# A change to a kernel

A Trainium2 kernel in Tile. Each change is traced through the code before it is run; then its result is given, and at the end why.

## The inputs

From the reference program:

~~~python
D_MODEL = 1024
BATCH = 1
SEQ = 1024
DEPTH = 1
ATT_HEADS = 8
ATT_KV_HEADS = 2
ATT_HEAD_DIM = 64
ATT_GROUP = ATT_HEADS // ATT_KV_HEADS
WINDOW = 128
ATT_BLOCK = 128
RET_HEADS = 4
RET_KEY_DIM = 128
RET_VAL_DIM = 256
RET_CHUNK = 128
D_FF = -(-8 * D_MODEL // (3 * 256)) * 256
EPS = 1e-6
ATT_Q_W = ATT_HEADS * ATT_HEAD_DIM
ATT_KV_W = ATT_KV_HEADS * ATT_HEAD_DIM
RET_QK_W = RET_HEADS * RET_KEY_DIM
RET_V_W = RET_HEADS * RET_VAL_DIM
IN_WIDTHS = (ATT_Q_W, ATT_KV_W, ATT_KV_W, RET_QK_W, RET_QK_W, RET_V_W, RET_V_W, D_MODEL, D_MODEL)
D_IN = sum(IN_WIDTHS)
HEAD_DIM = 64
D_MIX = D_MODEL
D_ATTN = D_MIX // 2
D_SGU = D_MIX - D_ATTN
N_ATTN_HEADS = D_ATTN // HEAD_DIM
N_SGU_GROUPS = D_SGU // HEAD_DIM
SGU_GROUP_DIM = D_SGU // N_SGU_GROUPS
D_IN_PROJ = 3 * D_ATTN + 2 * D_SGU
DILATED_BRANCHES = ((128, 1), (512, 4), (2048, 16))
SGU_CHUNK = 128
D_FF_2 = 4 * D_MODEL
N_REL_BUCKETS = 32
REL_MAX_DISTANCE = 1024
RMS_EPS = 1e-6
LN_EPS = 1e-5
NEG_INF = -1e30
def setup_inputs(seed=0):
    out = dict(first_inputs(seed))
    for name, value in second_inputs(seed + 1).items():
        if name != "x":
            out[name + "_2"] = value
    return out
def setup_inputs(seed=0):
    import zlib
    import numpy as np
    out = dict(_drawn_inputs(seed))
    spreads = {}
    factors = {'norm_mix': 2.763,
     'att_sinks': 28.688,
     'ret_gn_gain': 6.773,
     'norm_ffn': 3.451,
     'sgu_ln_b_2': 5.431}
    for name, (base, spread) in spreads.items():
        noise = np.random.default_rng([zlib.crc32(name.encode()), seed]).standard_normal(out[name].shape)
        drawn = base * np.exp(spread * noise) if base else spread * noise
        out[name] = __import__('jax').numpy.asarray(drawn.astype(out[name].dtype))
    for name, factor in factors.items():
        out[name] = (out[name] * factor).astype(out[name].dtype)
    return out
~~~

## The kernel

This version passes the check below. Parts that the changes do not touch are left out, as marked.

~~~python
from collections import deque
from contextlib import ExitStack
import numpy as np
import concourse.bass as bass
import concourse.tile as tile
from concourse import mybir
from concourse._compat import with_exitstack
F32 = mybir.dt.float32
F32R = mybir.dt.float32r
AF = mybir.ActivationFunctionType
ALU = mybir.AluOpType
PSUM = bass.MemoryType.PSUM
DRAM = bass.MemoryType.DRAM
P = 128
D = 1024
SEQ = 1024
NT = SEQ // P
# ... lines 18 to 22 left out
O_AQ, O_AK, O_AV, O_RQ, O_RK, O_RV, O_RG, O_GA, O_GR = 0, 512, 640, 768, 1280, 1792, 2816, 3840, 4864
RET_LOG_G = np.log(1.0 - np.exp2(-5.0 - np.arange(4, dtype=np.float64)))
ORD_S, ORD_M, ORD_V = (1, 2, 5, 6, 3, 7, 4), (1, 5, 6, 3, 2, 7, 4), (2, 1, 5, 6, 3, 7, 4)
# ... lines 26 to 28 left out
def _constants():
    c = {}
    ident = np.eye(P, dtype=np.float32)
    j = np.arange(P)[:, None].astype(np.float64)
    i = np.arange(P)[None, :].astype(np.float64)
    dect, dq = [], []
# ... lines 35 to 38 left out
    dk = np.exp(RET_LOG_G[None, :] * (127.0 - j)) * 128.0 ** -0.5
# ... lines 40 to 70 left out
class Act:
# ... lines 72 to 74 left out
        self.missing = set()
# ... lines 76 to 81 left out
        if (kp, half) not in self.t:
# ... lines 83 to 87 left out
    def half(self, kt, half):
        self.ensure(range(4 * half, 4 * half + 4))
        h, l = self.t[(kt // 2, half)]
        return h[:, kt % 2, :], l[:, kt % 2, :]
# ... lines 92 to 96 left out
class Rows:
    def __init__(self, k):
        self.k = k
        self.xn, self.rows, self.done, self.first, self.keep = {}, {}, set(), [], {}
    def turn(self, t):
        k, nc = self.k, self.k.nc
        while t not in self.xn:
            k.pump(None if k.act else 1)
        z, th, o = self.xn.pop(t), t // 4, (t % 4) * P
        if t % 4 == 0:
            for kt in range(0, 8, 2):
                self.rows[kt, th] = k.S("zr", [P, 2, 512])
            if th == 0:
                self.first = [(k.S("zh", [P, 2, 512], F32R), k.S("zl", [P, 2, 512], F32R)) for _ in range(2)]
        for q in range(2):
            tp = k.PT("tp")
            for s in range(4):
                nc.tensor.transpose(tp[:, s, :], z[:, (4 * q + s) * P : (4 * q + s + 1) * P], k.ident)
            src = [tp[:, 2 * e : 2 * e + 2, :] for e in range(2)]
            first = [[x[:, :, o : o + P] for x in y] for y in self.first] if q == 1 and th == 0 else []
            for e, (hi, lo) in enumerate(first):
                nc.scalar.copy(hi, src[e])
            for e in range(2):
                (nc.vector.tensor_copy if e else nc.scalar.copy)(self.rows[4 * q + 2 * e, th][:, :, o : o + P], src[e])
# ... lines 121 to 137 stand in the diff
    def ensure(self, tiles):
        super().ensure([x for t in tiles for x in (t, ("s", t))])
class Kern:
    NS = 43
    def __init__(self, ctx, tc, a):
        self.tc, self.nc, self.a = tc, tc.nc, a
        self.cp = ctx.enter_context(tc.tile_pool(name="cp", bufs=1))
        self.sp = ctx.enter_context(tc.tile_pool(name="sp", bufs=self.NS))
        self.rp = ctx.enter_context(tc.tile_pool(name="rp", bufs=2))
        self.hp = ctx.enter_context(tc.tile_pool(name="hp", bufs=6))
        self.mp = ctx.enter_context(tc.tile_pool(name="mp", bufs=24))
        self.pm = ctx.enter_context(tc.tile_pool(name="pm", bufs=4, space=PSUM))
        self.pt = ctx.enter_context(tc.tile_pool(name="pt", bufs=3, space=PSUM))
        self.pv = ctx.enter_context(tc.tile_pool(name="pv", bufs=1, space=PSUM))
        self.dp = ctx.enter_context(tc.tile_pool(name="dp", bufs=1, space=DRAM))
        self.n = 0
        self.pend, self.act = deque(), []
        self.parts, self.own_load = {}, {}
        self.chunks, self.pieces = [], []
# ... lines 157 to 159 left out
        self.ahead, self.cap = 1, 10 ** 9
# ... lines 161 to 163 left out
        self.new = 1
# ... lines 165 to 168 left out
    def S(self, name, shape=(P, 1024), dt=F32):
        return self.sp.tile(list(shape), dt, tag="s", name=self.nm(name))
    def H(self, name, shape=(P, 512), dt=F32):
        return self.hp.tile(list(shape), dt, tag="h", name=self.nm(name))
    def M(self, name, n):
        return self.mp.tile([P, 8], F32, tag="m", name=self.nm(name))[:, :n]
    def PM(self, name):
        return self.pm.tile([P, 512], F32, tag="mm", name=self.nm(name))
# ... lines 177 to 179 left out
        return self.pt.tile([P, 4, P], F32, tag="tp", name=self.nm(name))
    def PV(self, name):
        return self.pv.tile([P, 512], F32, tag="pv", name=self.nm(name))
    def pump(self, new=None):
        old = list(self.act)
        if self.oldest:
            for g in old:
                self._step(g)
            old = []
        for _ in range(self.new if new is None else new):
            if not self.pend or len(self.act) >= self.most:
                break
            g = self.pend.popleft()
            self.act.append(g)
            self._step(g)
        for g in reversed(old):
            self._step(g)
# ... lines 197 to 201 left out
    def drain(self, new=None):
        while self.pend or self.act:
            self.pump(new)
    def add_chunk(self, loads):
        self.chunks.append({"loads": loads, "left": 0})
        return len(self.chunks) - 1
    def add_piece(self, key, ck, shape, src):
        def emit(r):
            hi = self.S("wh", shape, F32R)
            lo = self.S("wl", shape, F32R)
            self.split(*src(hi, lo, r), late=True)
            return hi, lo
        self.add_emit(key, ck, emit)
# ... lines 215 to 218 left out
    def split(self, hi, lo, s, late=False):
# ... lines 220 to 227 left out
    def flush(self, n=None):
        n = len(self.late) if n is None else n
        ops, self.late = self.late[:n], self.late[n:]
        for op in ops:
            op()
    def load_raw(self, upto):
        while self.raw_next < len(self.chunks) and self.raw_next <= upto and self.raw_live < 2:
            ck = self.raw_next
# ... lines 236 to 241 left out
    def split_next(self):
        key, ck, emit = self.pieces[self.n_split]
# ... lines 244 to 257 left out
    def tick(self):
        n = len(self.late)
        for _ in range(2):
            if self.n_split < min(self.cap, len(self.pieces)) and self.n_split - self.n_used < self.ahead:
                self.split_next()
        self.flush(n)
    def get(self, key):
        while key not in self.ready:
            self.flush()
            self.split_next()
        if key in self.open:
            self.flush()
        self.n_used += 1
        return self.ready.pop(key)
# ... lines 272 to 287 stand in the diff
        for u, key in enumerate(keys):
            def src(hi, lo, r, u=u):
                return hi, lo, r[:, : nkt * ncol].rearrange("p (k c) -> p k c", k=nkt)[:, u * n : (u + 1) * n, :]
            self.add_piece(key, ck, [P, n, ncol], src)
    def s_chunks(self, specs):
        emits = []
        for name, w, ca, cb, *halves in specs:
            if halves:
                ck = self.add_chunk([
                    ((lambda r, s=s: r.rearrange("p (k s c) -> p k s c", k=8, s=2)[:, :, s, :]),
                     w[:, c0 : c0 + P].rearrange("(k p) c -> p k c", p=P)) for s, c0 in enumerate((ca, cb))])
                view = lambda r: r.rearrange("p (k s j c) -> p k j s c", k=8, s=2, j=2)
            elif cb == ca + P:
                ck = self.add_chunk([self.w_cols(w, 0, 8, ca, 256)])
                view = lambda r: r.rearrange("p (k s c) -> p k s c", k=8, s=2)
            else:
                ck = self.add_chunk([
# ... lines 305 to 308 left out
        def put(i, n):
            ck, e = emits[i]
# ... lines 311 to 349 left out
    def d_chunks(self, w, k0, m, key, order, cols=(0, 512), n=512, late=False):
# ... lines 351 to 354 left out
        ck = {(kh, ch): self.add_chunk([self.w_cols(w[ch], k0 + m * kh, m, cols[ch], n)])
              for kh, ch in ((0, 0), (0, 1), (1, 1), (1, 0))[: 3 if apart else 4]}
        at = {1: (0, 0), 3: (1, 1), 7: (0, 1), 2: (1, 0)}
# ... lines 358 to 372 left out
        def piece(p, j):
# ... lines 374 to 383 left out
            def emit(r):
# ... lines 385 to 397 left out
                lo = self.S("wl", shape, F32R)
# ... lines 399 to 405 left out
                elif not apart and p == 2:
                    sub(tmp[j], src, tmp[j])
                if p == 4:
                    (own if apart else tmp).pop(j)
                return hi, lo
            self.add_emit(f"{key}:{p}_{j}", ck[at[p]] if p in at else None, emit)
        for p in order:
            for j in range(nj):
                piece(p, j)
    def s_group(self, ps, w, ops, first):
        nc = self.nc
        hi, lo = w
        for i, (xh, xl) in enumerate(ops):
# ... lines 419 to 427 stand in the diff
            c = self.PM("c")
            self.s_group(c, w, op(2), True)
            t = self.S("p25", [P, 2, 512])
            nc.scalar.copy(t[:, 0, :], c)
            self.tick()
            saved[i] = [t, None]
            self.pump()
        def hoist5(i):
            n = pairs[i][0]
            w = self.get(f"{n}:5")
            b = self.PM("b")
            self.s_group(b, w, op(5), True)
            nc.scalar.copy(saved[i][0][:, 1, :], b)
# ... lines 441 to 445 left out
        for i, (n, ev) in enumerate(pairs):
# ... lines 447 to 474 left out
            else:
# ... lines 476 to 482 left out
                ev(1, 1, a, t25[:, 1, :])
                ev(1, 0, a, p4)
                self.tick()
                self.pump()
    def t_group(self, ps, w, X, half, kts, cs=0):
        nc = self.nc
        hi, lo = w
        n = len(kts)
        for i, kt in enumerate(kts):
            xh, xl = X.half(kt, half)
            wh, wl = hi[:, kt, cs : cs + P], lo[:, kt, cs : cs + P]
            nc.tensor.matmul(ps, wh, xh, start=(kt == 0), stop=False, skip_group_check=True)
            nc.tensor.matmul(ps, wh, xl, start=False, stop=False, skip_group_check=True)
# ... lines 496 to 508 stand in the diff
        for i, (kt, wh, wl) in enumerate(ws):
            xh, xl = X.tok(kt, t)
            nc.tensor.matmul(ps, xh, wh, start=(i == 0), stop=False)
            nc.tensor.matmul(ps, xh, wl, start=False, stop=False)
            nc.tensor.matmul(ps, xl, wh, start=False, stop=(i == n - 1))
            if n == 8 and i == 3 and self.mid_pump:
                self.pump()
                if mid is not None:
                    mid()
    def rstd(self, ssq, n, scale, eps):
        nc = self.nc
        v, w = self.M("rv", n), self.M("rw", n)
        nc.gpsimd.tensor_scalar(v, ssq, scale, eps, op0=ALU.mult, op1=ALU.add)
# ... lines 522 to 524 left out
    def norm_rows(self, xt, t, g_bc, done):
# ... lines 526 to 530 left out
        nc.vector.scalar_tensor_tensor(xn, xt, r, g_bc, op0=ALU.mult, op1=ALU.mult)
# ... lines 532 to 536 left out
    def plan(self):
        a = self.a
        w_in = a["w_in"][0]
        def m_full(w, c0, key):
            for c in range(2):
                self.m_chunk(w, 4 * c, 4, c0, 512, [f"{key}_{2 * c}", f"{key}_{2 * c + 1}"])
# ... lines 543 to 552 stand in the diff
            for j in range(2):
                v = wao[256 * j : 256 * j + 256, 512 * c : 512 * c + 512].rearrange("(k p) c -> p k c", p=64)
                loads.append((lambda r, j=j: r[64 * j : 64 * j + 64].rearrange("p (k c) -> p k c", k=4), v))
            ck = self.add_chunk(loads)
            for u in range(2):
                def src(hi, lo, r, u=u):
                    return hi, lo, r.rearrange("p (k c) -> p k c", k=4)[:, :, u * 256 : u * 256 + 256]
                self.add_piece(f"ao{2 * c + u}", ck, [P, 4, 256], src)
        self.d_chunks(a["w_ret_o"][0], 0, 4, "ro", ORD_S)
        self.d_chunks(a["w_out"][0], 0, 4, "wo", ORD_S)
        self.d_chunks((a["w_gate"][0], a["w_up"][0]), 0, 4, "gu", ORD_V, (0, 0))
# ... lines 564 to 583 left out
    def run(self):
        nc, a = self.nc, self.a
        self.plan()
        dp = self.dp
        self.ident = self.cp.tile([P, P], F32, name="ident")
        self.mhalf = self.cp.tile([P, 8], F32, name="mhalf")
        nc.vector.memset(self.mhalf, -0.5)
        X = Rows(self)
# ... lines 592 to 603 left out
        self.new = 0
# ... lines 605 to 612 left out
        rv_d = dp.tile([SEQ, 1024], F32, name="rv_d")
        turns = {(2, 0): (1, 2), (2, 1): (3,), (2, 3): (4,), (1, 0): (5,), (1, 1): (6,), (1, 2): (7,)}
        def rv_evac(p, s, ps):
            th, ch = self.OUT[p]
            t = 4 * th + s
            for i in turns.get((p, s), ()):
                X.turn(i)
            if p == 2:
                self.pump(1)
            if (p, s) == (5, 0):
                self.small_columns()
            if p == 4:
                self.ahead = 3
            if p in (2, 5, 6):
                nc.scalar.copy(self.part(p, s), ps)
                return
            f = self.H("vt")
            if p == 4:
                nc.scalar.copy(f, ps)
# ... lines 632 to 646 stand in the diff
        nc, a = self.nc, self.a
        self.gnr = self.cp.tile([16, P], F32, name="gnr")
        for r, n, key in ((0, 8, "ret_gn_gain"), (8, 4, "sgu_ln_g_2"), (12, 4, "sgu_ln_b_2")):
            nc.sync.dma_start(self.gnr[r : r + n, :], a[key][0].rearrange("(r c) -> r c", c=P))
        self.sink = self.cp.tile([P, 8], F32, name="sink")
        nc.sync.dma_start(self.sink, a["att_sinks"][0].partition_broadcast(P))
    def small_columns(self):
        nc, a = self.nc, self.a
        self.nsink = self.cp.tile([P, 8], F32, name="nsink")
        nc.vector.tensor_scalar(self.nsink, self.sink, -1.0, None, op0=ALU.mult)
        gcol = self.cp.tile([P, 16], F32, name="gcol")
        tp = self.PT("tp")
        nc.tensor.transpose(tp[:, 0, 0:16], self.gnr, self.ident[0:16, 0:16])
# ... lines 660 to 662 left out
    def block1(self, X):
        nc, a, dp = self.nc, self.a, self.dp
        gate_d = {k: [dp.tile([P, 1024], F32, name=f"{k}_d{i}") for i in range(8)] for k in ("RG", "GA", "GR")}
        rg_d, ga_d, gr_d = (gate_d[k] for k in ("RG", "GA", "GR"))
        def gate_ev(k, i):
            def ev(th, c, ps, add):
                src, f = ps, None
                if add is not None:
                    src = f = self.H("f")
                    nc.vector.tensor_tensor(f, ps, add, ALU.add)
                g = self.H("g") if k == "RG" or f is None else f
                nc.scalar.activation(g, src, AF.Tanh, scale=0.5)
                if k == "RG":
                    nc.vector.scalar_tensor_tensor(g, g, 1.0, src, op0=ALU.add, op1=ALU.mult)
# ... lines 677 to 693 stand in the diff
            f = self.H("f")
            nc.vector.tensor_tensor(f, ps, add, ALU.add)
            return f
        aq = [None] * 4
        def aq_ev(u):
            puts = {}
            def ev(th, c, ps, add):
                t = 2 * u + c
                if t not in puts:
                    aq[t], puts[t] = self.query_operand()
                puts[t](th, total(ps, add))
                if u == 1:
                    nc.sync.dma_start(aq_d[t, th], aq[t].pop(th).bitcast(F32))
            return ev
        kv = {}
        def ak_ev(th, c, ps, add):
            if not kv:
                kv["k"], kv["put"] = self.key_operand()
                kv["v"] = self.S("avt")
            if c == 0:
                kv["put"](th, total(ps, add))
            else:
# ... lines 716 to 725 stand in the diff
            for h in range(2):
                tp = self.PT("tp")
                for s in range(4):
                    t = 4 * h + s
                    nc.tensor.transpose(tp[:, s, :], avt[:, t * P : t * P + P], self.ident)
                nc.vector.tensor_copy(av[:, 512 * h : 512 * h + 512], tp.rearrange("p a b -> p (a b)"))
# ... lines 732 to 791 stand in the diff
        while self.a_done < 2:
            self.a_split(True)
        self.ahead = 2
        for i in range(8, 16, 2):
            for th in range(2):
                rows[i, th] = self.S("mg", [P, 2, 512])
        gates = deque()
        def gate_load():
            if finals:
                i, th = finals.popleft()
                t, sl = self.S("gm", [P, 2, 512]), slice(512 * th, 512 * th + 512)
                nc.sync.dma_start(t[:, 0, :], gr_d[i][:, sl])
                nc.sync.dma_start(t[:, 1, :], m_d[i][:, sl])
# ... lines 805 to 830 left out
        def wo_evac(p, s, ps):
            th, ch = self.OUT[p]
            t = 4 * th + s
            sl = res[t][:, 512 * ch : 512 * ch + 512]
# ... lines 835 to 840 left out
        self.ahead = 2
        self.d_run("wo", 8, 4, ORD_S, wo_evac)
        self.ffn1(X2, x1_d)
    def ffn1(self, X, x1_d):
        nc, a, dp = self.nc, self.a, self.dp
        mid_d = dp.tile([DFF // P, P, 1024], F32, name="mid_d")
        sg = {}
# ... lines 848 to 868 left out
        self.ahead, self.a_ahead = 2, 4
        self.d_run("gu", "gu", 4, ORD_V, gu_evac, feat=True, keep=X.keep)
        sg.clear()
        def gate_ev(i):
            def ev(th, c, ps, add):
                t = self.S("sg", [P, 2, 512]) if (i + c, 1 - th) not in sg else sg[i + c, 1 - th][1]
                sl = t[:, th, :]
                sg[i + c, th] = (sl, t)
                src = ps
                if add is not None:
                    nc.vector.tensor_tensor(sl, ps, add, ALU.add)
                    src = sl
                nc.scalar.activation(sl, src, AF.Silu)
            return ev
        def up_ev(i):
            def ev(th, c, ps, add):
                sl, t = sg[i + c, th]
                f = self.H("f")
                src = ps
                if add is not None:
                    nc.vector.tensor_tensor(f, ps, add, ALU.add)
                    src = f
                nc.vector.tensor_tensor(f, sl, src, ALU.mult)
                nc.sync.dma_start(mid_d[i + c][:, 512 * th : 512 * th + 512], f)
                sg[i + c, th] = None
                if sg.get((i + c, 1 - th), 0) is None:
                    del sg[i + c, 0], sg[i + c, 1]
            return ev
        pairs = []
        for i in range(4, DFF // P, 2):
            pairs += [(f"G{i}", gate_ev(i)), (f"U{i}", up_ev(i))]
# ... lines 900 to 911 stand in the diff
        for t in range(NT):
            res.append(self.S("x1"))
            nc.sync.dma_start(res[t], x1_d[t])
        Z = Rows(self)
        for ci, (k0, m) in enumerate(self.dchunks):
# ... lines 917 to 920 left out
            def evac(p, s, ps):
                th, ch = self.OUT[p]
                t = 4 * th + s
                sl = res[t][:, 512 * ch : 512 * ch + 512]
                nc.vector.tensor_tensor(sl, ps, sl, ALU.add)
                if last:
                    if p == 2 and s == 0:
                        self.pend.append(self.sgu_tables())
                    if p in (2, 4):
                        self.pend.append(self.final_chain(res[t], t, gf, gm, x2_d[t], Z.xn))
                    if p == 4 and s > 1:
                        Z.turn(s - 2)
                elif p in (7, 4):
                    self.a_load()
# ... lines 935 to 940 left out
    def d_queue(self, mid_d, chunks):
        self.mid_d, self.mid_rows, self.a_ready = mid_d, {}, {}
        self.a_todo = deque((c, k0, m, kept, p, j) for c, k0, m, o, kept in chunks for p in o for j in range((m + 1) // 2))
        self.a_rows = deque((k0 + m * kh + 2 * j, min(2, m - 2 * j), th) for c, k0, m, o, kept in chunks
                            for kh, th in ((0, 0), (0, 1), (1, 1), (1, 0)) for j in range((m + 1) // 2))
        self.a_tmp, self.a_done, self.a_used, self.a_ahead = {}, 0, 0, 4
        self.a_ok = lambda c, p: True
        self.a_given = None
    def a_load(self, n=1):
        for _ in range(n):
# ... lines 951 to 954 left out
    def a_split(self, force=False, s=0):
        if not self.a_todo:
            return
        c, k0, m, kept, p, j = self.a_todo[0]
# ... lines 959 to 963 left out
        while not self.a_ok(c, p) or any(q[x] not in self.mid_rows for x in need):
# ... lines 965 to 970 left out
        hi, lo = self.S("midh", [P, n, 512], F32R), self.S("midl", [P, n, 512], F32R)
# ... lines 972 to 989 left out
        self.split(hi, lo, y, late=True)
        if not kept and p in (7, 4):
            for y in need:
                del self.mid_rows[q[y]]
        self.a_ready[c, p, j] = hi, lo
    def part(self, p, s):
        th, ch = self.OUT[p]
# ... lines 997 to 1004 left out
        for _ in range(2):
# ... lines 1006 to 1009 left out
    def d_run(self, key, c, m, order, evac, feat=False, n=512, keep=None):
# ... lines 1011 to 1013 left out
        keep = {} if keep is None else keep
# ... lines 1015 to 1060 left out
    def query_operand(self):
        nc = self.nc
        q = {}
        def put(h, ps):
# ... lines 1065 to 1068 left out
            for s in range(2):
                pr, po = slice(64 * s, 64 * s + 64), slice(64 - 64 * s, 128 - 64 * s)
                nc.vector.tensor_tensor(t[po, s, :], ps[pr, :], t[pr, s, :].bitcast(F32), ALU.subtract)
        return q, put
    def key_operand(self):
        nc = self.nc
        k = [self.S("kst", dt=F32R) for _ in range(3)]
        def put(h, ps):
            sl = slice(512 * h, 512 * h + 512)
# ... lines 1078 to 1080 left out
            for s in range(2):
                pr, po = slice(64 * s, 64 * s + 64), slice(64 - 64 * s, 128 - 64 * s)
# ... lines 1083 to 1089 left out
        th = q0 // 512
# ... lines 1091 to 1099 left out
    def att1_quad(self, n, u, aq, ak, av, att):
        nc = self.nc
        nk = P if n == 0 else 2 * P
        nh = nk // P
# ... lines 1104 to 1109 left out
        for s in range(2):
            for j in range(2):
                h, x = 4 * s + 2 * u + j, 2 * s + j
                nc.vector.tensor_tensor_reduce(
                    out=z[:, x, :nk], in0=sc[s][:, 256 * j : 256 * j + nk], in1=self.alibi[h][:, c0:], scale=-0.125,
                    scalar=self.nsink[:, h : h + 1], op0=ALU.add, op1=ALU.min, accum_out=nm[:, x : x + 1])
                nc.scalar.activation(z[:, x, :nk], z[:, x, :nk], AF.Exp, bias=nm[:, x : x + 1], scale=-1.0,
# ... lines 1117 to 1121 left out
        nc.vector.tensor_tensor(den, den, es, ALU.add)
        nc.vector.reciprocal(den, den)
        pT = self.S("pT", [P, 8, P])
        for s in range(2):
            tp = self.PT("tp")
# ... lines 1127 to 1137 stand in the diff
            for j in range(2):
                x = 2 * s + j
                for e in range(nh):
                    kb = n - nh + 1 + e
                    nc.tensor.matmul(pv[:, 64 * x : 64 * x + 64], pT[:, x * nh + e, :],
                                     av[:, kb * P + 64 * s : kb * P + 64 * s + 64], start=(e == 0), stop=(e == nh - 1))
        at = self.H("at", [P, 2, 2, 64])
        nc.vector.tensor_tensor(
            at.rearrange("p j s d -> p s j d"), pv[:, 0:256].rearrange("p (s j d) -> p s j d", s=2, j=2),
            den.rearrange("p (s j) -> p s j", s=2)[:, :, :, None].to_broadcast([P, 2, 2, 64]), ALU.mult)
        yield
        tp = self.PM("tq").rearrange("p (a b) -> p a b", b=P)
        for j in range(2):
            nc.tensor.transpose(tp[:, j, :], at[:, j].rearrange("p s d -> p (s d)"), self.ident)
        hi, lo = att.pair(u, n // 4)
        att.missing.discard(2 * n + u)
# ... lines 1154 to 1170 stand in the diff
                    t, self.rv_d[512 * b : 512 * b + 512, 256 * h : 256 * h + 256].rearrange("(t p) c -> p t c", p=P))
# ... lines 1172 to 1177 stand in the diff
            nc.tensor.matmul(tp[:, 0, :], kT[:, cs], qd[:, cs], start=True, stop=True)
            if c < 7:
                nc.tensor.transpose(tp[:, 1, :], kT[:, cs], self.ident)
# ... lines 1181 to 1187 stand in the diff
            if c == 0:
                st["mv"] = self.mp.tile([P, 8, 2], F32, tag="mv", name=self.nm("mv"), bufs=4)
            ps = self.PS("po")
            po, kv = ps[:, 0:256], ps[:, 256:512]
            nc.tensor.matmul(po, sd[:, 0, :], vc, start=True, stop=(c == 0))
            if c > 0:
                nc.tensor.matmul(po, qd[:, cs], st["S"], start=False, stop=True)
            if c < 7:
                nc.tensor.matmul(kv, sd[:, 1, :], vc, start=True, stop=True)
                new = self.hp.tile([P, 256], F32, tag="st", name=self.nm("st"), bufs=4)
                if c == 0:
                    nc.vector.tensor_copy(new, kv)
                else:
                    nc.vector.scalar_tensor_tensor(new, st["S"], gc, kv, op0=ALU.mult, op1=ALU.add)
                st["S"] = new
            o = st["o"][c // 4][:, c % 4, :]
            nc.scalar.copy(o, po)
            bs = self.M("bs", 6)
# ... lines 1206 to 1219 stand in the diff
                if c % 4 == 3:
                    yield
            for half in range(2):
                for f in range(2):
                    tp = self.PT("tp")
                    for s in range(4):
                        nc.tensor.transpose(tp[:, s, :], st["o"][half][:, s, f * P : f * P + P], self.ident)
                    sl = slice(512 * half, 512 * half + 512)
                    nc.vector.scalar_tensor_tensor(
                        rows[2 * h, half][:, f, :], tp.rearrange("p a b -> p (a b)"), self.gn2[:, 2 * h + f : 2 * h + f + 1],
# ... lines 1230 to 1236 stand in the diff
        nc.sync.dma_start(rb, a["rel_bias_2"])
        oh = self.S("oh", [32, L_BIAS])
        nc.sync.dma_start(oh, a["c_onehot"])
        rw = self.S("rw", [8, L_BIAS])
        nc.sync.dma_start(rw, a["c_row"].partition_broadcast(8))
        R = self.S("R", [8, L_BIAS])
        for lo, hi in ((0, L_CLS), (L_CLS, L_BIAS)):
            ps = self.PS("bias")
            nc.tensor.matmul(ps[0:8, : hi - lo], rb, oh[:, lo:hi], start=True, stop=True)
            nc.vector.scalar_tensor_tensor(R[:, lo:hi], ps[0:8, : hi - lo], 8.0, rw[:, lo:hi], op0=ALU.mult, op1=ALU.add)
        d1 = dp.tile([8, L_BIAS], F32, name="bias_d1")
        nc.sync.dma_start(d1, R)
        d2 = dp.tile([8, P, L_BIAS], F32, name="bias_d2")
        nc.sync.dma_start(d2, bass.AP(tensor=d1.tensor, offset=d1.offset, ap=[[L_BIAS, 8], [0, P], [1, L_BIAS]]))
        self.bias_d = d2
    def bias_load(self, off, n, name, heads=range(8)):
        d2 = self.bias_d
        per = 1024 // n
        tiles = []
# ... lines 1256 to 1263 left out
    def block2(self, Z, x2_d):
        nc, a, dp = self.nc, self.a, self.dp
        wsT, bT = self.sgu
        pieces = self.pieces8
# ... lines 1268 to 1271 left out
        self.ahead, self.a_ahead = 2, 4
# ... lines 1273 to 1326 left out
        self.ahead = 3
# ... lines 1328 to 1333 left out
        vc, cb = [], []
# ... lines 1335 to 1339 left out
        self.cap = next(i for i, p in enumerate(self.pieces) if p[0].startswith("wp0"))
# ... lines 1341 to 1365 left out
        self.ahead = 3
        self.d_run("qk", "qk", 4, ORD_V, qk_evac, feat=True, keep=Z.keep)
        Z.keep.clear()
        self.ahead, self.cap = 0, 10 ** 9
        cb += self.bias_load(0, 384, "cb", range(4, 8))
        MX = MixAct(self, "mx", 8)
        MX.expect(range(NT))
        MX.expect(("s", t) for t in range(NT))
        vb = [self.S("vb", [P, 2, 512]) for _ in range(5)]
        for m in range(9):
            lo, hi = max(0, P * m - 64), min(SEQ, P * m + 64)
# ... lines 1377 to 1382 left out
        def wp_group(t, ch, wl):
# ... lines 1384 to 1389 left out
            sl = ys[t][:, 512 * ch : 512 * ch + 512]
# ... lines 1391 to 1417 left out
        self.ahead = 2
# ... lines 1419 to 1456 left out
    def ffn2(self, X, x3_d, turned):
        nc, a, dp = self.nc, self.a, self.dp
# ... lines 1459 to 1468 left out
        def ff_evac(p, s, ps):
            th, ch = self.OUT[p]
            if p == 2 and 1 <= s <= NT - turned:
                X.turn(turned + s - 1)
            if p in (2, 5, 6):
                nc.scalar.copy(self.part(p, s), ps)
            else:
                relu2(4 * ch + s, th, ps, self.part(p, s) if p != 4 else None)
        X.queue("ff", ORD_V)
        self.ahead, self.a_ahead = 2, 4
        self.d_run("ff", "ff", 4, ORD_V, ff_evac, feat=True, keep=X.keep)
# ... lines 1480 to 1491 stand in the diff
            if last:
                gpo = self.bcast("gpo2", a["g_post_ffn_2"][0])
            sq, yg, xs = {}, {}, {}
            def evac(p, s, ps):
                th, ch = self.OUT[p]
                t = 4 * th + s
                sl = ys[t][:, 512 * ch : 512 * ch + 512]
                if ci == 0 and p in (ORD_M[0], 5, 6, 4):
                    nc.scalar.copy(sl, ps)
                else:
                    nc.vector.tensor_tensor(sl, ps, sl, ALU.add)
                if p in (7, 4) and not last:
                    self.a_load()
                if last and p in (3, 7):
                    xs[t] = self.S("x3")
                    nc.sync.dma_start(xs[t], x3_d[t])
                    sq[t] = q = self.M("osq", 2)
                    nc.scalar.activation(self.H("junk"), sl, AF.Square, accum_out=q[:, 0:1])
                    nc.gpsimd.tensor_scalar(q[:, 0:1], q[:, 0:1], 1.0 / D, EPS, op0=ALU.mult, op1=ALU.add)
                    yg[t] = self.S("yg")
                    nc.gpsimd.tensor_tensor(yg[t][:, 512 * ch : 512 * ch + 512], sl, gpo[:, 512 * ch : 512 * ch + 512], ALU.mult)
                if last and p in (2, 4):
                    nc.scalar.activation(self.H("junk"), sl, AF.Square, accum_out=sq[t][:, 1:2])
                    nc.vector.tensor_tensor(yg[t][:, 512 * ch : 512 * ch + 512], sl, gpo[:, 512 * ch : 512 * ch + 512], ALU.mult)
                    self.pend.append(self.out_chain(yg.pop(t), xs.pop(t), t, sq[t]))
            self.d_run(f"e{k0}", k0, m, ORD_M, evac)
        self.drain()
    def out_chain(self, yg, xt, t, sq):
        nc = self.nc
        r = yield from self.rstd(sq[:, 1:2], 1, 1.0 / D, sq[:, 0:1])
        for ch in range(2):
            sl = slice(512 * ch, 512 * ch + 512)
# ... lines 1524 to 1529 left out
    def sgu_tables(self):
# ... lines 1531 to 1540 left out
        for q in range(2):
            tp = self.PT("tp")
# ... lines 1543 to 1546 left out
        ps = self.PT("sgu")
# ... lines 1548 to 1563 left out
        ps = self.PT("sgu")
# ... lines 1565 to 1571 left out
    def sgu_in(self, half, sgu_d, MX):
        def load(i):
            r = self.H("sgr")
            self.nc.sync.dma_start(r, sgu_d[i][:, 512 * half : 512 * half + 512])
            return r
        nxt = load(0)
        yield
        for i in range(4):
            r, nxt = nxt, (load(i + 1) if i < 3 else None)
            yield
            hi, lo = MX.pair(2 + i // 2, half)
# ... lines 1583 to 1586 left out
    def dil_quad(self, kind, where, u, qs, ks, vt, bias, cls_d, MX=None):
# ... lines 1588 to 1593 left out
        else:
            n = where
            lo, hi = max(0, P * n - 64), min(SEQ, P * n + 192)
# ... lines 1597 to 1617 left out
        pT = self.S("pT", [P, 8, P])
# ... lines 1619 to 1664 left out
        tp = self.PM("tq").rearrange("p (a b) -> p a b", b=P)
        for j in range(2):
            nc.tensor.transpose(tp[:, j, :], co[:, P * j : P * j + P], self.ident)
        hi, lo = (z[:, :, (n % 4) * P : (n % 4) * P + P] for z in MX.pair(u, n // 4))
# ... lines 1669 to 1695 left out
~~~

## The check

Each version is built for the chip and then run in the instruction-level simulator with its race detector on. The run must end, and the outputs must be finite and agree with the reference within bounds. A version can fail by a data race, a semaphore race, a deadlock, NaN or inf, wrong values, a read of memory that it has not written, or a refusal by the build. The simulator fills memory that was never written with NaN and refuses most reads of bytes that still belong to an earlier tile. Tile gives a tile its slot at its first write; tiles of one tag take their slots in the order in which the code first writes them, while other ready work may be reordered; a deadlock over slots is found when the kernel is built.

## Change 1, to the kernel above

~~~diff
--- before.py
+++ after.py
@@ -121,17 +121,14 @@
             for e, (hi, lo) in enumerate(first):
                 nc.vector.tensor_tensor(lo, src[e], hi.bitcast(F32), ALU.subtract)
         self.done.add(t)
-    def queue(self, c, order, kept=False):
+    def queue(self, c, order):
         k = self.k
-        k.d_queue(None, [(c, 0, 4, order[1:], kept)])
+        k.d_queue(None, [(c, 0, 4, order[1:], False)])
         k.mid_rows = self.rows
         k.a_ok = lambda c, p: self.done >= set(range(4 if p == 1 else 8))
         k.a_given = c, 2
         for j in range(2):
             k.a_ready[c, 2, j] = self.first[j]
-    def half(self, kt, th):
-        hi, lo = self.keep[{(0, 0): 1, (1, 0): 2, (0, 1): 8, (1, 1): 4}[kt // 4, th]][kt % 4 // 2]
-        return hi[:, kt % 2, :], lo[:, kt % 2, :]
     def ops(self, p):
         return [tuple(x[:, i % 2, :] for x in self.keep[p][i // 2]) for i in range(4)]
 class MixAct(Act):
@@ -272,16 +269,6 @@
     def w_cols(self, w, kt0, nkt, c0, ncol):
         v = w[kt0 * P : (kt0 + nkt) * P, c0 : c0 + ncol].rearrange("(k p) c -> p k c", p=P)
         return (lambda r: r[:, : nkt * ncol].rearrange("p (k c) -> p k c", k=nkt)), v
-    def t2_chunk(self, wa, ca, wb, cb, keys):
-        def load(s):
-            return lambda r: r.rearrange("p (k s c) -> p k s c", k=8, s=2)[:, :, s, :]
-        va = wa[:, ca : ca + P].rearrange("(k p) c -> p k c", p=P)
-        vb = wb[:, cb : cb + P].rearrange("(k p) c -> p k c", p=P)
-        ck = self.add_chunk([(load(0), va), (load(1), vb)])
-        for u, key in enumerate(keys):
-            def src(hi, lo, r, u=u):
-                return hi, lo, r.rearrange("p (k s c) -> p k s c", k=8, s=2)[:, :, u, :]
-            self.add_piece(key, ck, [P, 8, P], src)
     def m_chunk(self, w, kt0, nkt, c0, ncol, keys):
         ck = self.add_chunk([self.w_cols(w, kt0, nkt, c0, ncol)])
         n = nkt // len(keys)
@@ -419,9 +406,16 @@
             nc.tensor.matmul(ps, hi[:, i], xh, start=(first and i == 0), stop=False, skip_group_check=True)
             nc.tensor.matmul(ps, hi[:, i], xl, start=False, stop=False, skip_group_check=True)
             nc.tensor.matmul(ps, lo[:, i], xh, start=False, stop=(i == 3), skip_group_check=True)
-    def s_run(self, op, pairs, at={}):
+    def s_run(self, X, pairs, at={}):
         nc = self.nc
         saved = {}
+        used = dict.fromkeys(range(1, 8), 0)
+        def op(p):
+            used[p] += 1
+            ops = X.ops(p)
+            if used[p] == len(pairs):
+                del X.keep[p]
+            return ops
         def hoist2(i):
             n = pairs[i][0]
             w = self.get(f"{n}:2")
@@ -496,13 +490,6 @@
             nc.tensor.matmul(ps, wl, xh, start=False, stop=(kt == hi.shape[1] - 1), skip_group_check=True)
             if n == 8 and i == 3 and self.mid_pump:
                 self.pump()
-    def t_unit(self, w, X, evac, kts=range(8)):
-        for half in range(2):
-            ps = self.PM("mm")
-            self.t_group(ps, w, X, half, kts)
-            self.tick()
-            evac(half, ps)
-            self.pump()
     def m_group(self, ps, X, t, ws, mid=None):
         nc = self.nc
         n = len(ws)
@@ -543,10 +530,9 @@
         self.d_chunks(w_in, 0, 4, "rv", ORD_V, (O_RV, O_RV + 512), late=True)
         pairs = [(f"{k}{i}", w_in, o + P * i, o + P * i + P)
                  for k, o in (("RG", O_RG), ("GA", O_GA), ("GR", O_GR)) for i in range(0, 8, 2)]
+        pairs += [(f"RQ{h}", w_in, O_RQ + P * h, O_RK + P * h) for h in range(4)]
         pairs += [("AQ1", w_in, P, 256 + P, True), ("AK", w_in, O_AK, O_AK + P), ("AQ0", w_in, 0, 256, True)]
         self.s_chunks(pairs)
-        for h in range(4):
-            self.t2_chunk(w_in, O_RQ + P * h, w_in, O_RK + P * h, [f"rq{h}", f"rk{h}"])
         wao = a["w_att_o"][0]
         for c in range(2):
             loads = []
@@ -632,15 +618,10 @@
             else:
                 nc.vector.tensor_tensor(f, ps, self.part(p, s), ALU.add)
             nc.sync.dma_start(rv_d[t * P : (t + 1) * P, 512 * ch : 512 * ch + 512], f)
-        X.queue("rv", ORD_V + (8,), kept=True)
+        X.queue("rv", ORD_V)
         self.ahead, self.a_ahead = 2, 4
         self.d_run("rv", "rv", 4, ORD_V, rv_evac, keep=X.keep)
         self.new = 1
-        while len(X.keep) < 8:
-            self.a_split(True)
-            if ("rv", 8, 1) in self.a_ready:
-                X.keep[8] = [self.a_ready.pop(("rv", 8, j)) for j in range(2)]
-        self.flush()
         self.rv_d = rv_d
         self.block1(X)
     def small_tables(self):
@@ -677,17 +658,33 @@
                 nc.sync.dma_start(gate_d[k][i + c][:, 512 * th : 512 * th + 512], g)
             return ev
         aq_d = {(t, th): dp.tile([P, 2, 512], F32, name=f"aq_d{t}_{th}") for t in (2, 3) for th in range(2)}
+        rq_d, rk_d = ([dp.tile([P, 1024], F32, name=f"{k}_d{h}") for h in range(4)] for k in ("rq", "rk"))
         self.dk = self.cp.tile([P, 4], F32, name="dk")
-        def tables():
+        def decays():
             dec = self.S("dec")
             nc.sync.dma_start(dec, a["c_main"][:, P : 9 * P])
             self.dect = [dec[:, P * h : P * (1 + h)] for h in range(4)]
             self.dq = [dec[:, P * (4 + h) : P * (5 + h)] for h in range(4)]
             nc.sync.dma_start(self.dk, a["c_main"][:, 9 * P :])
+        def tables():
             alibi = [self.S(f"alibi{i}") for i in range(2)]
             for i in range(2):
                 nc.sync.dma_start(alibi[i], a["c_alibi"][:, 1024 * i : 1024 * i + 1024])
             self.alibi = [alibi[h // 4][:, (h % 4) * 256 : (h % 4) * 256 + 256] for h in range(8)]
+        def rqk_ev(h):
+            def ev(th, c, ps, add):
+                f, src = self.H("f"), ps
+                if add is not None:
+                    nc.vector.tensor_tensor(f, ps, add, ALU.add)
+                    src = f
+                if c == 0:
+                    nc.vector.tensor_tensor(
+                        f.rearrange("p (c i) -> p c i", i=P), src.rearrange("p (c i) -> p c i", i=P),
+                        self.dq[h][:, None, :].to_broadcast([P, 4, P]), ALU.mult)
+                elif add is None:
+                    nc.scalar.copy(f, ps)
+                nc.sync.dma_start((rk_d if c else rq_d)[h][:, 512 * th : 512 * th + 512], f)
+            return ev
         def total(ps, add):
             if add is None:
                 return ps
@@ -716,10 +713,15 @@
                 nc.vector.tensor_tensor(kv["v"][:, 512 * th : 512 * th + 512], ps, add, ALU.add)
         self.ahead = 4
         pairs = [(f"{k}{i}", gate_ev(k, i)) for k in ("RG", "GA", "GR") for i in range(0, 8, 2)]
+        pairs += [(f"RQ{h}", rqk_ev(h)) for h in range(4)]
         pairs += [("AQ1", aq_ev(1)), ("AK", ak_ev), ("AQ0", aq_ev(0))]
-        self.s_run(X.ops, pairs)
-        tables()
-        self.ahead = 1
+        self.s_run(X, pairs, {11: decays, 18: tables})
+        for t in (2, 3):
+            aq[t] = {}
+            for th in range(2):
+                aq[t][th] = q = self.S("qst", [P, 2, 512], F32R)
+                nc.sync.dma_start(q.bitcast(F32), aq_d[t, th])
+        self.ahead = 2
         ak, avt, av = kv.pop("k"), kv.pop("v"), self.S("av")
         kv.clear()
         def av_tr():
@@ -732,60 +734,45 @@
                 yield
         att = Act(self, "att", 4)
         att.expect(range(16))
-        self.pend.append(av_tr())
-        for u in range(2):
-            for n in range(NT):
-                self.pend.append(self.att1_quad(n, u, aq, ak, av, att))
         m_d = [dp.tile([P, 1024], F32, name=f"m_d{i}") for i in range(8)]
         self.ret_chunks, self.ret_heads, rows = 32, 4, {}
-        qk = []
-        for h in range(4):
-            qd, kT = self.S("qd"), self.S("kT")
-            def q_ev(half, ps):
-                nc.vector.tensor_tensor(
-                    qd[:, 512 * half : 512 * half + 512].rearrange("p (c i) -> p c i", i=P),
-                    ps.rearrange("p (c i) -> p c i", i=P),
-                    self.dq[h][:, None, :].to_broadcast([P, 4, P]), ALU.mult)
-            self.t_unit(self.get(f"rq{h}"), X, q_ev)
-            if h == 0:
-                for t in (2, 3):
-                    aq[t] = {}
-                    for th in range(2):
-                        aq[t][th] = q = self.S("qst", [P, 2, 512], F32R)
-                        nc.sync.dma_start(q.bitcast(F32), aq_d[t, th])
-            self.t_unit(self.get(f"rk{h}"), X, lambda half, ps: nc.scalar.copy(kT[:, 512 * half : 512 * half + 512], ps))
-            qk.append((qd, kT))
-            if h % 2:
-                self.queue_retention((h - 1, h), qk, rg_d, rows)
-                self.new = 2
+        ret = [self.retention(h, rq_d[h], rk_d[h], rg_d, rows) for h in range(4)]
+        chunks = [[ret[h][c] for h in (2 * g, 2 * g + 1)] for g in range(2) for c in range(10)]
+        quads = [self.att1_quad(4 * half + n, u, aq, ak, av, att) for half in range(2) for u in range(2) for n in range(4)]
+        lag, none = 2, iter(())
+        self.pend.extend([av_tr(), none, none])
+        for i in range(lag + 20):
+            self.pend.append(quads[i] if i < 16 else none)
+            self.pend.extend(chunks[i - lag] if i >= lag else [none, none])
+        self.new = 3
         self.d_queue(None, [(0, 0, 4, ORD_S, False), (8, 8, 4, ORD_S, False)])
         self.mid_rows = rows
         finals = deque((i, th) for p in (2, 3, 7, 4) for th, ch in (self.OUT[p],)
                        for i in range(4 * ch, 4 * ch + 4))
         left = [16]
         self.a_ok = lambda k0, p: self.ret_heads <= (2 if p == 1 else 0) if k0 == 0 else left[0] <= {1: 12, 2: 8}.get(p, 0)
-        def gload(i):
-            t = self.S("tga")
-            nc.sync.dma_start(t, ga_d[i])
+        def gload(g):
+            half, i = divmod(g, 8)
+            t = self.S("tga", [P, 512])
+            nc.sync.dma_start(t, ga_d[i][:, 512 * half : 512 * half + 512])
             return t
-        tga = gload(0)
-        while att.missing:
+        tga, ao = gload(0), {}
+        for g in range(16):
+            half, i = divmod(g, 8)
+            while any(2 * n + u in att.missing for n in range(4 * half, 4 * half + 4) for u in range(2)):
+                self.pump()
+            if i // 2 not in ao:
+                ao[i // 2] = self.get(f"ao{i // 2}")
+            st, tg, tga = self.S("m1", [P, 512]), tga, gload(g + 1) if g < 15 else None
+            po = self.PM("ao")
+            self.t_group(po, ao[i // 2], att, half, range(4), cs=P * (i % 2))
+            self.tick()
+            nc.vector.scalar_tensor_tensor(st, tg, 1.0, po, op0=ALU.add, op1=ALU.mult)
+            nc.sync.dma_start(m_d[i][:, 512 * half : 512 * half + 512], st)
+            if g >= 11:
+                self.a_split()
             self.pump()
-        for i in range(8):
-            if i % 2 == 0:
-                ao = self.get(f"ao{i // 2}")
-            st, tg, tga = self.S("m1"), tga, gload(i + 1) if i < 7 else None
-            for half in range(2):
-                sl = slice(512 * half, 512 * half + 512)
-                po = self.PM("ao")
-                self.t_group(po, ao, att, half, range(4), cs=P * (i % 2))
-                self.tick()
-                nc.vector.scalar_tensor_tensor(st[:, sl], tg[:, sl], 1.0, po, op0=ALU.add, op1=ALU.mult)
-                if i >= 5:
-                    self.ahead = 2
-                    self.a_split()
-                self.pump()
-            nc.sync.dma_start(m_d[i], st)
+        ao.clear()
         self.new = 1
         while self.ret_chunks or self.ret_heads > 2:
             self.pump()
@@ -900,12 +887,11 @@
         self.ahead = 3
         n = len(pairs)
         self.d_queue(mid_d, [(k0, k0, m, ORD_M, False) for k0, m in self.dchunks])
-        self.s_run(X.ops, pairs, {
+        self.s_run(X, pairs, {
             n - 7: self.bias_build,
             n - 3: lambda: self.pend.append(self.d_first()),
             n - 2: lambda: setattr(self, "ahead", 4),
             n - 1: lambda: self.a_load(6)})
-        X.keep.clear()
         x2_d = [dp.tile([P, 1024], F32, name=f"x2_d{t}") for t in range(NT)]
         res = []
         self.ahead, self.a_ahead = 2, 4
@@ -1127,11 +1113,7 @@
             for j in range(2):
                 for e in range(nh):
                     nc.tensor.transpose(tp[:, j * nh + e, :], z[:, 2 * s + j, e * P : e * P + P], self.ident)
-            dst = pT[:, 2 * nh * s : 2 * nh * (s + 1), :]
-            if s == 0:
-                nc.scalar.copy(dst, tp[:, : 2 * nh, :])
-            else:
-                nc.vector.tensor_copy(dst, tp[:, : 2 * nh, :])
+            nc.scalar.copy(pT[:, 2 * nh * s : 2 * nh * (s + 1), :], tp[:, : 2 * nh, :])
         yield
         pv = self.PV("pv")
         for s in range(2):
@@ -1154,17 +1136,17 @@
         o = (n % 4) * P
         nc.scalar.copy(hi[:, :, o : o + P], tp[:, 0:2, :])
         nc.vector.tensor_tensor(lo[:, :, o : o + P], tp[:, 0:2, :], hi[:, :, o : o + P].bitcast(F32), ALU.subtract)
-    def queue_retention(self, heads, qk, rg_d, rows):
-        parts = [self.retention(h, *qk[h], rg_d, rows) for h in heads]
-        for gens in zip(*parts):
-            self.pend.extend(gens)
-    def retention(self, h, qd, kT, rg_d, rows):
-        nc = self.nc
-        v = []
+    def retention(self, h, rq_d, rk_d, rg_d, rows):
+        nc = self.nc
+        v, qk, sg = [], [], []
         gc = float(np.exp(RET_LOG_G[h] * 128.0))
         st = {"S": None, "o": [None, None], "mv": None}
         g_dec = self.dect[h]
-        def vload():
+        def load():
+            for src in (rk_d, rq_d):
+                t = self.S("rqk")
+                nc.sync.dma_start(t, src)
+                qk.append(t)
             for b in range(2):
                 t = self.S("rvh", [P, 4, 256])
                 nc.sync.dma_start(
@@ -1172,6 +1154,7 @@
                 v.append(t.rearrange("p t c -> p (t c)"))
             yield
         def chunk(c):
+            kT, qd = qk
             cs = slice(c * P, c * P + P)
             vc = v[c // 4][:, 256 * (c % 4) : 256 * (c % 4) + 256]
             tp = self.PT("tp")
@@ -1181,7 +1164,7 @@
             sd = self.H("sd", [P, 2, P])
             nc.vector.tensor_tensor(sd[:, 0, :], tp[:, 0, :], g_dec, ALU.mult)
             if c < 7:
-                nc.vector.tensor_scalar(sd[:, 1, :], tp[:, 1, :], self.dk[:, h : h + 1], None, op0=ALU.mult)
+                nc.scalar.activation(sd[:, 1, :], tp[:, 1, :], AF.Copy, scale=self.dk[:, h : h + 1])
             yield
             if c % 4 == 0:
                 st["o"][c // 4] = self.S("ro", [P, 4, 256])
@@ -1206,14 +1189,15 @@
             nc.vector.bn_stats(bs, o)
             nc.vector.bn_aggr(st["mv"][:, c, :], bs)
             self.ret_chunks -= 1
+            if c == 5:
+                for f in range(2):
+                    sg.append(self.S("sgr"))
+                    nc.sync.dma_start(sg[f], rg_d[2 * h + f])
         def finish():
             yield
             r = yield from self.rstd(st["mv"][:, :, 1], 8, 1.0, EPS)
-            sg = [self.S("sgr") for _ in range(2)]
             for half in range(2):
                 rows[2 * h, half] = self.S("rrow", [P, 2, 512])
-            for f in range(2):
-                nc.sync.dma_start(sg[f], rg_d[2 * h + f])
             for c in range(8):
                 o = st["o"][c // 4][:, c % 4, :]
                 nc.vector.tensor_scalar(o, o, st["mv"][:, c, 0:1], r[:, c : c + 1], op0=ALU.subtract, op1=ALU.mult)
@@ -1230,7 +1214,7 @@
                         sg[f][:, sl], op0=ALU.mult, op1=ALU.mult)
                     yield
             self.ret_heads -= 1
-        return [vload()] + [chunk(c) for c in range(8)] + [finish()]
+        return [load()] + [chunk(c) for c in range(8)] + [finish()]
     def bias_build(self):
         nc, a, dp = self.nc, self.a, self.dp
         rb = self.cp.tile([32, 8], F32, name="rb")
@@ -1480,12 +1464,11 @@
         pairs = [(f"F{i}", lambda th, c, ps, add, i=i: relu2(i + c, th, ps, add)) for i in range(8, DFF2 // P, 2)]
         self.ahead = 3
         self.d_queue(mid_d, [(k0, k0, m, ORD_M, False) for k0, m in self.echunks])
-        self.s_run(X.ops, pairs, {
+        self.s_run(X, pairs, {
             len(pairs) - 3: lambda: self.pend.append(self.d_first()),
             len(pairs) - 2: lambda: setattr(self, "ahead", 4),
             len(pairs) - 1: lambda: self.a_load(6)})
         self.ahead, self.a_ahead = 2, 4
-        X.keep.clear()
         ys = [self.S("y2") for _ in range(NT)]
         for ci, (k0, m) in enumerate(self.echunks):
             last = ci == len(self.echunks) - 1
~~~

### Trace

1. Hunks in order.
- `Rows.queue` loses `kept`, and `Rows.half` goes.
- `t2_chunk` and `t_unit` go.
- `s_run` takes X and deletes `X.keep[p]` at its last use.
- `plan` moves RQ/RK into `s_chunks`.
- The order-8 operand (4 "s" tiles) goes.
- `rq_d`/`rk_d` in DRAM, `rqk_ev`, and `decays` at 11 and `tables` at 18 are new.
- The queue mixes quads with retention, `new = 3`, and the `ao` pieces are kept in a dict. `tga`/`m1` become [P,512].
- The pT copies both go to ScalarE.
- `retention` loads from DRAM, one multiply moves to ScalarE, and `sgr` loads at c == 5.
- The ffn calls pass X.

2. Operand 8. Its only readers were `half` through key 8 and the removed loop, and `ops(p)` serves 1 to 7. The loop's `self.flush()` goes with it. `get` flushes for weights, but lines 1011 to 1060 are left out, so a late split of the last operand there cannot be seen. Tile orders accesses by trace order, so a low half flushed after its read would be a fault. `tick` flushes the ops that were late when it was called, and seven products follow order 4's last split, so nothing printed leaves one open.

3. `used[p] == len(pairs)`. Is each p asked for once per pair? `hoist2` asks for `op(2)` and `hoist5` for `op(5)`; the other calls are in left-out lines. The list `ops` is built before the `del`, so the last caller still holds its views.

4. Pairs: 12 gates + 4 RQ + 3 = 19, indices 0 to 18. RQ0 is index 12, and `decays` at 11 writes `dec` before `rqk_ev(0)` reads `self.dq[0]`. `plan` and `block1` append in the same order: gates, RQ, AQ1, AK, AQ0. RQ has ca = 768 + 128h and cb = 1280 + 128h, so it takes the `else` branch, whose body is left out.

5. `rqk_ev`. For c = 0 with `add`, f = ps + add, then f = f * dq in place with identical patterns. For c = 0 without `add`, f is first written by the product. For c = 1 without `add`, `nc.scalar.copy(f, ps)` writes it; with `add`, the sum does. All four cases write f before the DMA. Columns 0:512 and 512:1024 fill each of the 8 DRAM tiles. `load` reads `(rk_d, rq_d)` and `chunk` unpacks `kT, qd = qk`, so the names agree. DRAM tiles are tracked, so the reads wait.

6. ScalarE scale. `activation(..., AF.Copy, scale=self.dk[:, h:h+1])` has a [P,1] fp32 pointer in SBUF and a PSUM source. The Trainium skill (ScalarE: Activation LUTs) gives scale as an immediate or a per-partition pointer, so it is legal. `sd` is fp32 in SBUF.

7. Queue order. The first triple is av_tr, none, none. Then i = 0..21 adds quad i and chunks[i-2]. i = 2 gives both loads of heads 0 and 1, i = 3 chunk 0, i = 10 chunk 7, i = 11 finish, i = 12 the loads of heads 2 and 3, and i = 21 their finish. `load` issues everything in its first step, so `qk` and `v` are filled before chunk 0. `sg` is filled at c == 5, before `finish`. The reused exhausted iterator ends at its first step; `_step` is left out.

8. The "st" tag: two heads, each old plus new, makes 4 of 4. "mv": two heads finishing and two starting makes 4 of 4. PSUM pools are unchanged at 4 + 3 + 1 = 8 banks. No cycle is seen there.

9. The "s" tag, 43 slots, during `s_run`. Kept operands fall from 8 x 4 = 32 to 28, and `dec` plus two `alibi` add 3, giving at most 31. That is no growth over the old 32.

10. The "s" tag in the new mixed phase. The last pair runs with `ahead = 4`, so `ao0` to `ao3` can all be split: 8 slots. The dict keeps them to g = 8..15, since half 1 reuses each. The old code used each piece once and moved on.

11. Count at i = 13, one triple per pump:
- Base: dec 1, alibi 2, kst 3, av 1, qst for u = 1 half 1 2, making 9.
- Quads in flight, z or pT: about 3.
- att: half 0 takes 4 and half 1 u = 0 takes 2, making 6.
- Heads 0, 1 in `finish`: ro 4, sgr 4, making 8.
- Heads 2, 3 loaded: rqk 4, rvh 4, making 8.
- ao 8, tga 2, m1 1, making 11.

The total is 45 against 43.

12. Count at i = 15. `finish` has a first yield, the rstd, two yields in the c loop, then four transpose steps. Its first `rrow` writes come near here: 2. Heads 2 and 3 have written `ro` for c = 0: 2. att is at 8. The sum is 9 + 3 + 8 + (4 + 4 + 2) + (8 + 2) + 8 + 3 = 51.

13. Can reordering free enough? Ready work on other engines may pass a stalled first write, but `finish` needs new `rrow` slots, quads 14 and 15 need new z and pT, and the ao groups need new `m1`. These stand behind the stalled tile in tag order. Only about 2 to 4 tiles (an old pT, an m1) can drain, leaving about 47.

14. How exact is the method? Applied to the old code at head 2 it gives more than 43, and that version builds. So the estimate can run a few slots high. The new peak is about 8 above the 43 slots. `self.most`, the z allocation and the quad's first yield are in left-out lines; a low `most` would stretch the queue and reduce the overlap.

15. Remaining: `m_d` is written in halves over all columns, and each `while` on `att.missing` covers n = 4·half..4·half+3 for both u. The order half, u, n matches. With the first 8 quads done, half 0 of `att` is complete. For the pT copies, both s write disjoint ranges of 2·nh.

16. Weighing. Data flow, names and operand rules close on printed lines. The open point is slot pressure: four ao pieces held while two heads finish, two start and the last quads run. The forecast is that the build will find a slot cycle in this phase, with real doubt from the unseen limits.

Verdict before the run: it deadlocks (chance of passing: 45 in 100).

### Result

The version deadlocked.

~~~text
DeadlockException: Deadlock detected!
Tile m1_876_4643 (needed by I-4659, InstTensorScalarPtr from kernel.py::770) is waiting for a slot of tag 's' of pool 'sp' (bufs=43); all of that tag's slots are held by alibi0_575_3498, alibi1_576_3499, atth0_0_659_3839, atth0_1_847_4542, atth1_0_753_4183, attl0_0_660_3840, attl0_1_848_4543, attl1_0_754_4184, av_605_3630, dec_422_2509, kst_553_3365, kst_554_3366, kst_555_3367, pT_870_4614, qst_602_3624, qst_604_3628, ro_671_3879, ro_676_3890, ro_765_4223, ro_769_4234, rqk_858_4588, rqk_859_4590, rqk_862_4596, rqk_863_4598, rvh_860_4592, rvh_861_4594, rvh_864_4600, rvh_865_4602, sgr_792_4322,  [cut]
Tile tp_891_4706 (needed by I-4707, InstMatmult from kernel.py::1115) is waiting for a slot of tag 'tp' of pool 'pt' (bufs=3); all of that tag's slots are held by tp_885_4685, tp_887_4691, tp_890_4700.
If the tiles on a line above must be live at the same time, raise bufs= for their tag or give some of them another tag.
  line 1675, in kernel: with tile.TileContext(nc) as tc:
~~~

## Trying a fix

Step 11 found it. `m1_876` needs a slot of tag 's' (43) while `ro_671` to `ro_769` and `sgr_792` belong to heads finishing and `rqk_858` to `rvh_865` to heads loading. The list is cut. The repair tried here is to separate the head pairs and delay weight splits beyond `ao`.

~~~diff
--- before.py
+++ after.py
@@ -722,5 +722,5 @@
                 aq[t][th] = q = self.S("qst", [P, 2, 512], F32R)
                 nc.sync.dma_start(q.bitcast(F32), aq_d[t, th])
-        self.ahead = 2
+        self.ahead = 0
         ak, avt, av = kv.pop("k"), kv.pop("v"), self.S("av")
         kv.clear()
@@ -741,6 +741,7 @@
         quads = [self.att1_quad(4 * half + n, u, aq, ak, av, att) for half in range(2) for u in range(2) for n in range(4)]
         lag, none = 2, iter(())
+        chunks[10:10] = [[none, none] for _ in range(5)]
         self.pend.extend([av_tr(), none, none])
-        for i in range(lag + 20):
+        for i in range(lag + len(chunks)):
             self.pend.append(quads[i] if i < 16 else none)
             self.pend.extend(chunks[i - lag] if i >= lag else [none, none])
@@ -771,4 +772,5 @@
             nc.sync.dma_start(m_d[i][:, 512 * half : 512 * half + 512], st)
             if g >= 11:
+                self.ahead = 2
                 self.a_split()
             self.pump()
~~~

Five empty places move the loads of heads 2 and 3 from i = 12 to 17, when the last quads have let go of keys and queries. Before that the count peaks near 40 of 43: base 9, z and pT 4, `att` 8, finishing heads 10, `ao` 8, `tga` 1. With `ahead` at 0 no `ro` piece is added there. The margin is three slots, and yields in left-out lines could shift it. Chance of passing: 66 in 100.

The patched version passed the check.

The run confirms that the slot cycle is gone; the patched version was not run on a chip. It cures the fault for the check: fewer tiles live together. It gives up most of the overlap of `finish` for heads 0 and 1 with the start of heads 2 and 3, and `ro` splits before g = 11. The overlap is not wholly gone: `finish` starts at i = 11 and has at least seven yields, so its last steps can meet the loads at i = 17. The count of 40 leaves out the second `tga` and the `m1` that step 11 counts; with them it is 42, so a margin of three slots is not shown. The estimate and the quads' release times rest on left-out lines. Neither part of the repair was tested alone, so the run does not show that both are needed.

## Why change 1 failed

The rule comes from the message: when every slot of a tag is held and the releases need first writes that stand behind the waiting tile, the build stops. Before the change each `ao` piece served both halves before the next was fetched, q and k of a head came from products instead of whole-row loads, and the `sgr` tiles were taken only in `finish`.

On a chip. The build stops while the instructions are being ordered, so no program exists and nothing reaches a chip.

The trace in hindsight. The forecast was right. Steps 10 and 11 decided it; step 11's moment, with heads 0 and 1 finishing and heads 2 and 3 loaded, is the one the printed holders show. The later peak of 51 in step 12 was not reached: the printed holders, which are in order of name up to the cut, include no `att` pair for u = 1 and half 1, and no `rrow`. Step 12 omits the `ro` weight pieces that `tick` may split ahead from g = 4, which the patched version holds back until g = 11. Step 8's "No cycle is seen there" about PSUM left out the `tp` wait that the message also reports, likely secondary. Steps 11 to 14 rest partly on estimates and on left-out lines such as `self.most`; the result settles that the demand exceeded 43.

To carry over. When a change interleaves phases that ran apart, add up one tag's slots at the overlap, including operands kept for a second pass and weight pieces that the look-ahead splits before their use.
